# Re-timing the weight hi/lo splits over the last up-projection groups of the convolution FFN

A Trainium2 kernel in raw Bass, reviewed for correctness before it was run.

## The reference

~~~python
import jax, jax.numpy as jnp
from jax import lax
import numpy as np
D_MODEL = 2048
BATCH = 1
SEQ = 256
DEPTH = 1
CHUNK = 64
EPS = 1e-6
ATTN_HEADS = 16
ATTN_KV_HEADS = 2
ATTN_HEAD_DIM = 64
ATTN_GROUP = ATTN_HEADS // ATTN_KV_HEADS
ATTN_WIDTH = ATTN_HEADS * ATTN_HEAD_DIM
ATTN_KV_WIDTH = ATTN_KV_HEADS * ATTN_HEAD_DIM
WINDOW = 128
WINDOW_CHUNKS = WINDOW // CHUNK
HG_WIDTH = D_MODEL - ATTN_WIDTH
HG_EXPAND = 128
HG_HEADS = HG_WIDTH // HG_EXPAND
HG_KEY_DIM = HG_EXPAND
HG_VAL_DIM = HG_WIDTH // HG_HEADS
HG_KEY_WIDTH = HG_HEADS * HG_KEY_DIM
D_MIX = ATTN_WIDTH + HG_WIDTH
D_FF = 5632
CONV_WIDTH = 3
SPLIT_SIZES = (ATTN_WIDTH, ATTN_KV_WIDTH, ATTN_KV_WIDTH, HG_KEY_WIDTH, HG_KEY_WIDTH, HG_WIDTH, HG_WIDTH)
SPLIT_POINTS = tuple(int(s) for s in np.cumsum(SPLIT_SIZES)[:-1])
D_IN_PROJ = int(sum(SPLIT_SIZES))
kernel_name = "hybrid_swa_hgrn2_convffn"
def rms_norm(x, gain):
    xf = x.astype(jnp.float32)
    y = xf * lax.rsqrt(jnp.mean(xf * xf, axis=-1, keepdims=True) + EPS)
    return (y * gain.astype(jnp.float32)).astype(x.dtype)
def alibi_slopes(n_heads):
    return jnp.asarray(np.array([2.0 ** (-8.0 * (h + 1) / n_heads) for h in range(n_heads)], dtype=np.float32))
def sliding_window_attention(q, k, v, q_gain, k_gain, sinks):
    B, S = q.shape[0], q.shape[1]
    nc = S // CHUNK
    qc = rms_norm(q.reshape(B, nc, CHUNK, ATTN_KV_HEADS, ATTN_GROUP, ATTN_HEAD_DIM), q_gain)
    kc = rms_norm(k.reshape(B, nc, CHUNK, ATTN_KV_HEADS, ATTN_HEAD_DIM), k_gain)
    vc = v.reshape(B, nc, CHUNK, ATTN_KV_HEADS, ATTN_HEAD_DIM)
    def band(t):
        tp = jnp.pad(t, ((0, 0), (WINDOW_CHUNKS - 1, 0), (0, 0), (0, 0), (0, 0)))
        return jnp.concatenate([tp[:, j:j + nc] for j in range(WINDOW_CHUNKS)], axis=2)
    kb, vb = band(kc), band(vc)
    scores = jnp.einsum('bnqhgd,bnkhd->bnhgqk', qc, kb).astype(jnp.float32) * (ATTN_HEAD_DIM ** -0.5)
    chunk_idx = jnp.arange(nc)
    q_pos = chunk_idx[:, None] * CHUNK + jnp.arange(CHUNK)[None, :]
    k_pos = (chunk_idx[:, None] - (WINDOW_CHUNKS - 1)) * CHUNK + jnp.arange(WINDOW)[None, :]
    dist = jnp.abs(q_pos[:, :, None] - k_pos[:, None, :]).astype(jnp.float32)
    valid = k_pos >= 0
    slopes = alibi_slopes(ATTN_HEADS).reshape(ATTN_KV_HEADS, ATTN_GROUP)
    scores = scores - slopes[None, None, :, :, None, None] * dist[None, :, None, None, :, :]
    scores = jnp.where(valid[None, :, None, None, None, :], scores, -1e30)
    sink = jnp.broadcast_to(sinks.astype(jnp.float32).reshape(1, 1, ATTN_KV_HEADS, ATTN_GROUP, 1, 1),
                            scores.shape[:-1] + (1,))
    probs = jax.nn.softmax(jnp.concatenate([scores, sink], axis=-1), axis=-1)[..., :-1]
    out = jnp.einsum('bnhgqk,bnkhd->bnqhgd', probs.astype(vb.dtype), vb)
    return out.reshape(B, S, ATTN_WIDTH)
def hgrn2(q, f, i, g, lower_bound, norm_gain):
    B, S = q.shape[0], q.shape[1]
    nc = S // CHUNK
    out_dtype = q.dtype
    qf = jax.nn.silu(q.astype(jnp.float32))
    forget = lower_bound + (1.0 - lower_bound) * jax.nn.sigmoid(f.astype(jnp.float32))
    kf = 1.0 - forget
    log_f = jnp.log(forget)
    def to_chunks(t, d):
        return t.reshape(B, nc, CHUNK, HG_HEADS, d).transpose(1, 0, 3, 2, 4)
    xs = (to_chunks(qf, HG_KEY_DIM), to_chunks(kf, HG_KEY_DIM),
          to_chunks(log_f, HG_KEY_DIM), to_chunks(i.astype(jnp.float32), HG_VAL_DIM))
    causal = jnp.tril(jnp.ones((CHUNK, CHUNK), dtype=bool))
    def step(state, inp):
        q_c, k_c, lf_c, v_c = inp
        b = jnp.cumsum(lf_c, axis=-2)
        rel = b[..., :, None, :] - b[..., None, :, :]
        decay = jnp.exp(jnp.where(causal[:, :, None], rel, -jnp.inf))
        scores = jnp.einsum('bhtd,bhsd,bhtsd->bhts', q_c, k_c, decay)
        intra = jnp.einsum('bhts,bhsv->bhtv', scores, v_c)
        inter = jnp.einsum('bhtd,bhdv->bhtv', q_c * jnp.exp(b), state)
        b_last = b[..., -1:, :]
        new_state = (jnp.exp(b_last)[..., 0, :, None] * state
                     + jnp.einsum('bhsd,bhsv->bhdv', k_c * jnp.exp(b_last - b), v_c))
        return new_state, intra + inter
    state0 = jnp.zeros((B, HG_HEADS, HG_KEY_DIM, HG_VAL_DIM), jnp.float32)
    _, ys = lax.scan(step, state0, xs)
    o = ys.transpose(1, 0, 3, 2, 4).reshape(B, S, HG_HEADS, HG_VAL_DIM)
    o = rms_norm(o, norm_gain)
    o = o * jax.nn.silu(g.astype(jnp.float32)).reshape(B, S, HG_HEADS, HG_VAL_DIM)
    return o.reshape(B, S, HG_WIDTH).astype(out_dtype)
def conv_ffn(h, w_up, conv_w, conv_b, w_down):
    S = h.shape[1]
    u = h @ w_up
    up = jnp.pad(u, ((0, 0), (CONV_WIDTH - 1, 0), (0, 0)))
    u = sum(conv_w[j] * up[:, j:j + S] for j in range(CONV_WIDTH)) + conv_b
    a, b = jnp.split(u, 2, axis=-1)
    return (jax.nn.silu(a) * b) @ w_down
def setup_inputs(seed: int = 0) -> dict:
    key = jax.random.key(seed)
    ks = jax.random.split(key, 16)
    nrm = jax.random.normal
    return {
        "x": nrm(ks[0], (BATCH, SEQ, D_MODEL), jnp.float32),
        "attn_norm": 1.0 + 0.02 * nrm(ks[1], (DEPTH, D_MODEL), jnp.float32),
        "w_in": nrm(ks[2], (DEPTH, D_MODEL, D_IN_PROJ), jnp.float32) * D_MODEL ** -0.5,
        "q_norm": 1.0 + 0.02 * nrm(ks[3], (DEPTH, ATTN_HEAD_DIM), jnp.float32),
        "k_norm": 1.0 + 0.02 * nrm(ks[4], (DEPTH, ATTN_HEAD_DIM), jnp.float32),
        "attn_sinks": 0.5 * nrm(ks[5], (DEPTH, ATTN_HEADS), jnp.float32),
        "hg_lb_logits": 0.5 * nrm(ks[6], (DEPTH + 1, HG_KEY_WIDTH), jnp.float32),
        "hg_norm": 1.0 + 0.02 * nrm(ks[7], (DEPTH, HG_VAL_DIM), jnp.float32),
        "w_out": nrm(ks[8], (DEPTH, D_MIX, D_MODEL), jnp.float32) * D_MIX ** -0.5,
        "ffn_norm": 1.0 + 0.02 * nrm(ks[9], (DEPTH, D_MODEL), jnp.float32),
        "w_ffn_up": nrm(ks[10], (DEPTH, D_MODEL, 2 * D_FF), jnp.float32) * D_MODEL ** -0.5,
        "ffn_conv_w": nrm(ks[11], (DEPTH, CONV_WIDTH, 2 * D_FF), jnp.float32) * CONV_WIDTH ** -0.5,
        "ffn_conv_b": 0.01 * nrm(ks[12], (DEPTH, 2 * D_FF), jnp.float32),
        "w_ffn_down": nrm(ks[13], (DEPTH, D_FF, D_MODEL), jnp.float32) * D_FF ** -0.5,
    }
def reference(x, attn_norm, w_in, q_norm, k_norm, attn_sinks, hg_lb_logits, hg_norm, w_out,
              ffn_norm, w_ffn_up, ffn_conv_w, ffn_conv_b, w_ffn_down):
    lower_bounds = jnp.cumsum(jax.nn.softmax(hg_lb_logits.astype(jnp.float32), axis=0), axis=0)
    for l in range(DEPTH):
        h = rms_norm(x, attn_norm[l])
        p = h @ w_in[l]
        aq, ak, av, hq, hf, hi, hg = jnp.split(p, SPLIT_POINTS, axis=-1)
        attn_out = sliding_window_attention(aq, ak, av, q_norm[l], k_norm[l], attn_sinks[l])
        hg_out = hgrn2(hq, hf, hi, hg, lower_bounds[l], hg_norm[l])
        mix = jnp.concatenate([attn_out, hg_out], axis=-1)
        x = x + mix @ w_out[l]
        h = rms_norm(x, ffn_norm[l])
        x = x + conv_ffn(h, w_ffn_up[l], ffn_conv_w[l], ffn_conv_b[l], w_ffn_down[l])
    return x
_drawn_inputs = setup_inputs
def setup_inputs(seed=0):
    import zlib
    import numpy as np
    out = dict(_drawn_inputs(seed))
    spreads = {}
    factors = {'attn_norm': 3.967,
     'q_norm': 8.0,
     'k_norm': 8.0,
     'attn_sinks': 8.0,
     'hg_norm': 6.236,
     'ffn_norm': 11.593,
     'ffn_conv_b': 24.499}
    for name, (base, spread) in spreads.items():
        noise = np.random.default_rng([zlib.crc32(name.encode()), seed]).standard_normal(out[name].shape)
        drawn = base * np.exp(spread * noise) if base else spread * noise
        out[name] = __import__('jax').numpy.asarray(drawn.astype(out[name].dtype))
    for name, factor in factors.items():
        out[name] = (out[name] * factor).astype(out[name].dtype)
    return out
~~~

## The kernel before

This version passed the check below.

Parts that the change does not touch are left out, as marked.

~~~python
import concourse.bass as bass
from concourse import mybir
from contextlib import ExitStack
F32 = mybir.dt.float32
F32R = mybir.dt.float32r
I32 = mybir.dt.int32
ACT = mybir.ActivationFunctionType
ALU = mybir.AluOpType
AX = mybir.AxisListType.X
P = 128
D_MODEL, SEQ, CHUNK = 2048, 256, 64
EPS = 1e-6
HEADS, KV_HEADS, HEAD_DIM = 16, 2, 64
HG_HEADS, HG_DIM = 8, 128
D_FF, CONV = 5632, 3
KT = D_MODEL // P
KT_FF = D_FF // P
TT = SEQ // P
RING = 4
HALF_UNIT = 512
FREE = 1
BANK_PAIRS = 2
GC = 256
GT = 512
Q_GROUPS = HEADS * HEAD_DIM // GC
PAIRS = HG_HEADS // 2
COL_Q, COL_KV = 0, HEADS * HEAD_DIM
COL_HQ = COL_KV + 2 * KV_HEADS * HEAD_DIM
COL_HF = COL_HQ + HG_HEADS * HG_DIM
COL_HI = COL_HF + HG_HEADS * HG_DIM
COL_HG = COL_HI + HG_HEADS * HG_DIM
BLOCK = 4
LEVELS = [4, 8, 16, 32, 64]
MASKED_LEVELS = LEVELS[:-1]
NARROW = 32
NL = len(LEVELS)
HALF = P // 2
UP_GROUPS = D_FF // GC
UP_PAIRS = D_FF // GT
OUT_GROUPS = D_MODEL // GT
COLUMN_TILES = [slice(0, HALF), slice(HALF, P)]
NARROW_TILES = [slice(k, k + NARROW) for k in range(0, P, NARROW)]
CHUNKS = KT // 4
Q_F0 = 1 + Q_GROUPS
QUADS_OUT = KT // 8
Q_OUT = Q_F0 + 4 * PAIRS
Q_UP = Q_OUT + QUADS_OUT * OUT_GROUPS
Q_DOWN = Q_UP + 2 * UP_GROUPS
QUADRUPLES = KT_FF // 2
COLUMN_PAIRS = OUT_GROUPS // 2
PATTERNS = ["CCCCSSSSSSSSSSSSSSSSSc", "CcSSSSSSSSSDSSSSSSSSCc"]
KINDS = "".join(PATTERNS)
SEVENS = PATTERNS[0].count("S")
SEVEN_AT = [[at for at, kind in enumerate(pattern) if kind == "S"] for pattern in PATTERNS]
EIGHT_AT = [[at for at, kind in enumerate(pattern) if kind != "S"] for pattern in PATTERNS]
RESIDENT_SUMS = 14
PARKED_SUMS = SEVENS - RESIDENT_SUMS
THIRD_SUM_IN_DRAM = tuple(range(0, 17, 2))
LAST_PARKED_TURN = 8
FIRST_PARKED_TURN = LAST_PARKED_TURN - PARKED_SUMS + 1
SEVEN_ORDER = [*range(FIRST_PARKED_TURN), *range(RESIDENT_SUMS, SEVENS), *range(FIRST_PARKED_TURN, RESIDENT_SUMS)]
K_PAIR_AT = [[SEVEN_ORDER[SEVEN_AT[pair].index(at)] if at in SEVEN_AT[pair] else SEVENS + EIGHT_AT[pair].index(at)
              for at in range(QUADRUPLES)] for pair in range(COLUMN_PAIRS)]
ADDED_BEHIND = (23, "a")
MERGE_BEHIND = [(22, "a"), (43, "b")]
OLD_RING = 4
SLOTS = 4
SMALL_SLOT = SLOTS - 1
# ... lines 69 to 77 left out
SLOT_OF = slots_in_turn()
HI_SLOTS = 2
SUM_STEP = (3, 1)
FIRST_SUM_UNIT, SUM_PAUSE = 16, (30, 38)
SCRATCH = 1024
G_OUT = 0
G_UP = G_OUT + OUT_GROUPS
G_DOWN = G_UP + 2 * UP_GROUPS
KEYS = 2 * P
PENALTIES = 12
FAR = -1e34
ROW = P * 4
EXP_MAX = 2.0 ** 62
FORGET_MIN = 2.0 ** -63
def hybrid_layer(nc, x, attn_norm, w_in, q_norm, k_norm, sinks, lb_logits, hg_norm, w_out,
                 ffn_norm, w_up, conv_w, conv_b, w_down, out):
    ctx = ExitStack()
    with ctx:
        def sb(name, shape, dt=F32):
            return ctx.enter_context(nc.sbuf_tensor(name, shape, dt))
        def sem(name):
            return ctx.enter_context(nc.semaphore(name))
# ... lines 100 to 116 left out
        N_SMALL = 2 * HG_HEADS + 3 + 2 * KT
        N_CONV = 2 * D_FF // P
        N_COLS = N_SMALL + (1 + CONV) * N_CONV
# ... lines 120 to 131 left out
        X_GAIN = [0, KT]
        LB = 2 * KT
        Q_GAIN = LB + 2 * HG_HEADS
        K_GAIN = Q_GAIN + 1
        HG_GAIN = Q_GAIN + 2
        C_BIAS = N_SMALL
# ... lines 138 to 165 left out
        U = sb_at(place, "U", [P, 2, SEQ + 2])
        C = sb_at(place, "C", [P, 3, 2, SEQ])
# ... lines 168 to 170 left out
        FE = sb_at(place, "FE", [P, 2, SEQ])
        setup_place = list(place)
        QE = sb_at(place, "QE", [P, 2, SEQ])
        GE = sb_at(place, "GE", [P, TT, GC])
        OG = sb_at(place, "OG", [P, TT, 2, P])
        V = sb_at(place, "V", [P, TT, 2 * P])
        SG = sb_at(place, "SG", [P, 2 * SEQ])
        SQ = sb_at(place, "SQ", [P, 2 * SEQ])
        RS = sb_at(place, "RS", [P, 2 * SEQ])
        ST = sb_at(place, "ST", [P, 2, 3, P])
        shared = list(place)
        K = sb_at(place, "K", [P, 2, SEQ])
        LF = sb_at(place, "LF", [P, 2 * SEQ])
        B = sb_at(place, "B", [P, 2 * SEQ])
        XK = sb_at(place, "XK", [P, NL, 2 * SEQ])
        QB = sb_at(place, "QB", [P, 2 * SEQ])
        KB = sb_at(place, "KB", [P, 2 * SEQ])
        twice_centre = sb_at(place, "twice_centre", [P, 2 * SEQ // BLOCK])
        ahead_of_e = list(place)
        E = sb_at(place, "E", [P, NL + 1, 2, 2 * SEQ // 2])
# ... lines 191 to 196 left out
        QN = sb_at(place, "QN", [P, 2, SEQ])
        PR = sb_at(place, "PR", [P, 4, KEYS])
        top = sb_at(place, "top", [P, 4, TT])
        place = list(setup_place)
        PT = sb_at(place, "PT", [P, 2, 2, 2, 2, P])
# ... lines 202 to 217 left out
        sums_in_dram = nc.dram_tensor("s_parked", (P, PARKED_SUMS * 2 * 3 * P), F32)
# ... lines 219 to 228 left out
        u_sums = nc.dram_tensor("u_sums", (SEVENS * 3 * P, 2 * GT), F32)
        u_sums_v = u_sums.ap().rearrange("(n j p) (c m) -> n j p c m", j=3, p=P, m=GT)
        parked = nc.dram_tensor("x2_parked", (SEQ, D_MODEL), F32)
        parked_v = parked.ap().rearrange("(t p) n -> p t n", p=P)
        bank = [ctx.enter_context(nc.psum_tensor(f"bank{i}", [P, 512], F32)) for i in range(8)]
# ... lines 234 to 288 left out
        x2_parked, x2_back = sem("x2_parked"), sem("x2_back")
        down_loaded = {piece: [sem(f"down_loaded_{piece}{n}") for n in range(SLOTS)] for piece in "ab"}
        third_sum_loaded = [sem(f"third_sum_loaded{n}") for n in range(SMALL_SLOT)]
        four_loaded = {piece: [sem(f"four_loaded_{piece}{n}") for n in range(SMALL_SLOT)] for piece in "ab"}
        sums_of_block_made = sem("sums_of_block_made")
        sums_copied, sums_added = sem("sums_copied"), sem("sums_added")
# ... lines 295 to 312 left out
        X_BANKS = 7
# ... lines 314 to 326 left out
        IG_QUADS = [Q_F0 + 4 * j + c for j in range(PAIRS) for c in (2, 3)]
        OF_I, OF_G = slice(0, GC), slice(GC, 2 * GC)
        CROSS, WITHIN = slice(P, 2 * P), 2 * P
# ... lines 330 to 347 left out
        def pieces_of(q):
            return "abc" if is_seven(*divmod(q, QUADRUPLES)) else "ab"
        def piece_number(q, piece):
            return Q_DOWN * RING + sum(len(pieces_of(n)) for n in range(q)) + "abc".index(piece)
# ... lines 352 to 363 left out
        LAST_OLD = piece_number(OLD_RING - 1, "b")
# ... lines 365 to 374 left out
        def slot_of(q, piece, as_lo):
            if SLOT_OF[q] == SMALL_SLOT:
                return slot3["ab".index(piece)][as_lo][:, :, :]
            return slots[SLOT_OF[q]][as_lo][:, blocks_of(q, piece), :]
        def raw_of(q, piece):
# ... lines 380 to 413 left out
        SUMS_BACK_AT = [5, 6]
        X2_BACK_AT = [[15, 17, 19, 20], [14, 16, 18, 19]]
        FIRST_HALF, SECOND_HALF = slice(0, GT // 2), slice(GT // 2, GT)
        def last_half(pair):
            return bank_q5(pair)[:, FIRST_HALF]
        AS_MERGED = [(1, 0), (0, 0), (0, 1), (1, 1)]
        LAST_BANKS = [(b, t) for b in range(2) for t in range(TT)]
# ... lines 421 to 425 left out
        def _(sp):
# ... lines 427 to 470 left out
            with sp.Fori(0, OUT_GROUPS) as n:
                for c in range(QUADS_OUT):
                    for i in range(RING):
                        load_unit(n * QUADS_OUT + Q_OUT + c, i, w_out_v, 8 * c + 2 * i, 2, n * GT, GT)
            def load_wide(n, ab):
                for half in range(2):
                    for i in range(RING):
                        load_unit(n * 4 + Q_UP + 2 * ab + half, i, w_up_v, 8 * half + 2 * i, 2, n * GT + ab * D_FF, GT)
            with sp.Fori(0, UP_PAIRS - 1) as n:
                for ab in range(2):
                    load_wide(n, ab)
            load_wide(UP_PAIRS - 1, 0)
            for half in range(2):
                load_channels(Q_DOWN - 2 + half, w_up_v, D_FF + (UP_GROUPS - 2 + half) * GC)
            def fetch_sums(pair):
                if pair == 0:
                    sp.wait_ge(gated_lo, UP_GROUPS)
                    sp.wait_ge(sum_parked, 16 * PARKED_SUMS)
                else:
# ... lines 490 to 499 left out
            def load_old(q):
                for r, piece in enumerate("ab"):
                    unit = piece_number(q, piece)
                    sp.wait_ge(units_split, unit + 1)
                    sp.dma_start(raw[:, unit % RING, :], w_down_v[:, 2 * K_PAIR_AT[0][q] + r, out_both(0)])\
                        .then_inc(loaded[unit % RING], 16)
            def wait_for_slot(q, piece):
                before = raw_piece_before(q, piece)
                if before is not None:
                    wait_until_used(sp, before)
                elif SLOT_OF[q] == 2:
                    wait_until_used(sp, LAST_OLD - {"a": 3, "b": 1, "c": 0}[piece])
                elif SLOT_OF[q] == SMALL_SLOT and piece == "b":
                    wait_until_used(sp, LAST_OLD)
            def load_seven(pair, at):
# ... lines 515 to 528 left out
            def load_four(pair, at):
                q = q_of(pair, at)
                for r, piece in enumerate("ab"):
                    wait_for_slot(q, piece)
                    sp.dma_start(raw_of(q, piece).rearrange("p b m -> p (b m)"),
# ... lines 534 to 625 left out
        def _(act):
# ... lines 627 to 714 left out
            def copy_halves(quad, n, banks):
                act.wait_ge(units_used, (quad + 2) * RING)
                if n == 0:
                    act.wait_ge(k_normed, 1)
                elif n <= Q_GROUPS:
                    act.wait_ge(w_in_taken, n + 1)
                else:
# ... lines 722 to 825 left out
            def f_slot_of_next(j, quad, last=False):
                act.wait_ge(units_used, (quad + 1) * RING)
                for t in range(TT):
                    done = act.activation(V[:, t, :], bank_ig[j][t][:, OF_I], ACT.Identity, scale=ss[:, t:t + 1])
                done.then_inc(v_made, 1)
                act.wait_ge(silu_q, j + 1)
                act.wait_ge(negated, 1)
                for t in range(TT):
                    done = act.activation(SG[:, t * GC:(t + 1) * GC], bank_ig[j][t][:, OF_G], ACT.Exp,
                                          scale=neg_ss[:, t:t + 1])
                done.then_inc(sg_exp, 1)
                make_hi(quad + 1, 0)
                sigmoid_rest(j * 3 + 2)
                make_hi(quad + 1, 1)
                act.wait_ge(o_made, j + 1)
                for n in range(TT * 2):
                    done = act.activation(SQ[:, n * P:(n + 1) * P], bank_o[:, n * P:(n + 1) * P], ACT.Square,
                                          accum_out=o_ss[:, n:n + 1])
                done.then_inc(o_squared, 1)
                act.wait_ge(o_squared, j + 1)
                act.activation(o_ss[:, :], o_ss[:, :], ACT.Ln, scale=1.0 / HG_DIM, bias=eps[:, :])\
                    .then_inc(o_ln, 1)
                act.wait_ge(o_ln, j + 1)
                act.activation(o_ss[:, :], o_ss[:, :], ACT.Exp, scale=-0.5).then_inc(o_rs, 1)
                make_hi(quad + 1, 2)
                if not last:
                    copy_halves(quad, Q_GROUPS + 2 * j + 2, banks_f[j + 1])
                make_hi(quad + 1, 3)
            q_slot(0, Q_F0 + 1, attention_ends=True)
            for j in range(PAIRS - 1):
                i_slot(j, j * 4 + Q_F0 + 2)
                g_slot(j, j * 4 + Q_F0 + 3)
                f_slot_of_next(j, j * 4 + Q_F0 + 4)
                q_slot(j + 1, j * 4 + Q_F0 + 5)
            i_slot(PAIRS - 1, Q_OUT - 2)
            g_slot(PAIRS - 1, Q_OUT - 1)
            f_slot_of_next(PAIRS - 1, Q_OUT, last=True)
            hg_mix_hi(PAIRS - 1)
            def second_norm(n):
                act.wait_ge(groups_evacuated, G_OUT + n + 1 + BANK_PAIRS)
                c = slice(n * GT, (n + 1) * GT)
                for t in range(TT):
                    second_hi_round(n, t, (CHUNKS + n) * TT + t, bank[4 + t])
                for t in range(TT):
                    act.activation(squares[:, t, c], xt[:, t, c], ACT.Square,
                                   accum_out=ss_part[:, t, n:n + 1]).then_inc(x_squared, 1)
                act.dma_start(parked_v[:, :, c], xt[:, :, c]).then_inc(x2_parked, 16)
            for i in range(RING):
                make_hi(Q_OUT + 2, i)
            for n in range(1, OUT_GROUPS):
                make_hi(Q_OUT + 2 * n + 1, 0)
                second_norm(n - 1)
                for i in range(1, RING):
                    make_hi(Q_OUT + 2 * n + 1, i)
                for i in range(RING):
                    make_hi(Q_OUT + 2 * n + 2, i)
            make_hi(Q_UP + 1, 0)
            second_norm(OUT_GROUPS - 1)
            make_hi(Q_UP + 1, 1)
            act.wait_ge(x_summed, 2)
            for t in range(TT):
                inverse_rms(t, TT + t)
            act.preload_act_table_set("silu_and_others")
            make_hi(Q_UP + 1, 2)
            spread_row(1)
            make_hi(Q_UP + 1, 3)
            for i in range(RING):
                make_hi(Q_UP + 2, i)
            def last_tap(work, c_tile, ab, g):
                act.wait_ge(groups_evacuated, work + BANK_PAIRS + G_UP + 1)
                for c in range(2):
                    col = g * 2 + ab * (N_CONV // 2) + c
                    act.activation(C[:, c_tile, c, :], U[:, c, 2:SEQ + 2], ACT.Identity,
                                   scale=cols[:, col + conv_col(2):col + conv_col(2) + 1],
                                   bias=cols[:, col + C_BIAS:col + C_BIAS + 1]).then_inc(tap2, 1)
            def some_hi(quad, units):
                for i in units:
                    if quad < Q_DOWN + 2:
                        make_hi(quad, i)
            def a_work(g, work):
                quad = work + Q_UP + 3
                some_hi(quad, [0])
                if g > 1:
                    act.wait_ge(ab_made, g - 1 + FREE)
                last_tap(work, 2 * (g % 2), 0, g)
                some_hi(quad, [1])
                act.wait_ge(tap0, work * 2 + 2)
                a = C[:, 2 * (g % 2), :, :].rearrange("p c t -> p (c t)")
                act.activation(a, a, ACT.Silu).then_inc(silu_a, 1)
                some_hi(quad, [2, 3])
            def b_work(g, work):
                quad = work + Q_UP + 3
                some_hi(quad, [0])
                last_tap(work, 1, 1, g)
                some_hi(quad, [1, 2])
                act.wait_ge(ab_made, g + 1 + FREE)
                act.copy(gated[:, g * 2:g * 2 + 2, 0:SEQ], C[:, 1, :, :]).then_inc(gated_hi, 1)
                some_hi(quad, [3])
            def hi_of_sums(g):
                blocks = C[:, 1, :, :].rearrange("p c (t m) -> p (c t) m", t=TT)
                if g == 7:
                    act.wait_ge(x2_parked, 16 * OUT_GROUPS)
                if g > RESIDENT_SUMS:
                    act.wait_ge(sum_parked, 16 * (g - RESIDENT_SUMS))
                act.wait_ge(s_made, g + 1)
                act.copy(gated[:, 2 * g, P:2 * P], blocks[:, 0, :])
                act.copy(s_tiles[g][0][:, :, :], blocks[:, 1:4, :]).then_inc(s_rounded, 1)
            def park_sums(g):
                act.wait_ge(s_split, g + 1)
                act.dma_start(sums_in_dram_v[:, g - RESIDENT_SUMS, :, :], at_the_end.bitcast(F32))\
                    .then_inc(sum_parked, 16)
            for n in range(UP_PAIRS):
                for g in (2 * n, 2 * n + 1):
                    a_work(g, 2 * n + g)
                    if g - 1 in range(RESIDENT_SUMS, SEVENS) and g % 2 == 0:
                        park_sums(g - 1)
                for g in (2 * n, 2 * n + 1):
                    if g == UP_GROUPS - 1:
                        act.wait_ge(sum_parked, 16 * PARKED_SUMS)
                    b_work(g, 2 * n + g + 2)
                    if g - 1 in range(RESIDENT_SUMS, SEVENS) and g % 2 == 1:
                        park_sums(g - 1)
                    if g < SEVENS:
                        hi_of_sums(g)
            def hi_of(pair, at):
                q = q_of(pair, at)
                for piece in pieces_of(q):
                    if piece == "c":
                        act.wait_ge(sums_of_block_made, seven_of(pair, at) + 1)
                    else:
                        wait_for_down(act, q, piece)
                    if q == OLD_RING:
                        act.wait_ge(units_split, {"a": LAST_OLD - 3, "b": LAST_OLD - 1, "c": LAST_OLD}[piece] + 1 + RING)
                    elif q == OLD_RING + 1:
                        act.wait_ge(units_split, LAST_OLD + 1 + RING)
                        wait_until_used(act, {"a": LAST_OLD - 3, "b": LAST_OLD - 2, "c": LAST_OLD - 1}[piece])
                    else:
                        wait_until_used(act, hi_piece_before(q, piece))
                    act.copy(hi_slot(q, piece), raw_of(q, piece)).then_inc(units_hi, 1)
                    if (q, piece) in MERGE_BEHIND:
                        copy_partial(MERGE_BEHIND.index((q, piece)))
            def copy_partial(pair):
                wait_until_used(act, piece_number(q_of(pair, SEVEN_AT[pair][-1]), "c"))
                act.copy(partial, bank_p1(pair)[:, :]).then_inc(partial_copied, 1)
            for pair in range(COLUMN_PAIRS):
                for at in range(QUADRUPLES):
                    if q_of(pair, at) >= OLD_RING:
                        hi_of(pair, at)
                    if pair == 1 and at == 1:
                        act.wait_ge(out_added, 4)
                        act.dma_start(out_v[:, :, out_both(0)], x2[:, :, :]).then_inc(stored, 16)
            for n, (b, t) in enumerate(LAST_BANKS[:-1]):
                act.wait_ge(out_added, 4 + n + 1)
                act.dma_start(out_v[:, t, out_columns(1, b)], x2[:, t, b * GT:(b + 1) * GT]).then_inc(stored, 16)
            for n, half in enumerate((FIRST_HALF, SECOND_HALF)):
                c = out_columns(1, 1)
                act.wait_ge(out_added, 8 + n)
                act.dma_start(out_v[:, 1, c.start + half.start:c.start + half.stop],
                              x2[:, 1, GT + half.start:GT + half.stop]).then_inc(stored, 16)
            act.wait_ge(stored, 16 * (1 + len(LAST_BANKS) + 1))
        @block.vector
        def _(dve):
            def make_lo(quad, i):
                dve.wait_ge(units_hi, quad * RING + i + 1)
                dve.tensor_tensor(w_lo[:, i, :], raw[:, i, :], w_hi[:, i, :].bitcast(F32), ALU.subtract)\
                    .then_inc(units_split, 1)
            def evacuate(banks, n, units, dst):
                dve.wait_ge(units_used, units + RING)
                b0, b1 = banks
                dve.tensor_reduce(dst[:, 0, :], b0[:, :].rearrange("p (h t) -> p t h", h=2), AX, ALU.add)
                dve.tensor_reduce(dst[:, 1, :], b1[:, :].rearrange("p (h t) -> p t h", h=2), AX, ALU.add)\
                    .then_inc(u_summed, 1)
# ... lines 998 to 1299 left out
                        level_mask[:, l, :, :].rearrange("p t c -> p (t c)").bitcast(I32)
                        .rearrange("p (n w) -> p n w", w=w),
                        banks[b][:, at:at + P].rearrange("p (n w) -> p n w", w=w)).then_inc(st_written, 1)
                dve.wait_ge(st_written, (n + 1) * NL)
                dve.sem_inc(st_turn, 1)
                dve.copy_predicated(st, block_mask[:, :, :].rearrange("p t c -> p (t c)").bitcast(I32),
                                    banks[1][:, WITHIN:WITHIN + TT * P]).then_inc(st_made, 1)
            def g_slot(j, quad):
                make_lo(quad + 1, 0)
                make_lo(quad + 1, 1)
                gather_scores(j, 0)
                make_lo(quad + 1, 2)
                gather_scores(j, 1)
                make_lo(quad + 1, 3)
            def f_slot_of_next(j, quad, last=False):
                clamp(j * 3 + 2)
                make_lo(quad + 1, 0)
                dve.wait_ge(sg_made, j * 3 + 3)
                for t in range(TT):
                    last_of = dve.scalar_tensor_tensor(GE[:, t, :], bank_ig[j][t][:, OF_G], ss[:, t:t + 1],
                                                       SG[:, t * GC:(t + 1) * GC], ALU.mult, ALU.mult)
                last_of.then_inc(silu_g, 1)
                make_lo(quad + 1, 1)
                dve.wait_ge(o_rs, j + 1)
                dve.wait_ge(silu_g, j + 1)
                for t in range(TT):
                    for h in range(2):
                        n = t * 2 + h
                        last_of = dve.scalar_tensor_tensor(OG[:, t, h, :], bank_o[:, n * P:(n + 1) * P],
                                                           o_ss[:, n:n + 1], GE[:, t, h * P:(h + 1) * P],
                                                           ALU.mult, ALU.mult)
                last_of.then_inc(o_gated, 1)
                make_lo(quad + 1, 2)
                if not last:
                    take_halves(Q_GROUPS + 2 * j + 2, banks_f[j + 1], SG[:, :].rearrange("p (a t) -> p a t", a=2))
                make_lo(quad + 1, 3)
            q_slot(0, Q_F0 + 1, attention_ends=True)
            for j in range(PAIRS - 1):
                i_slot(j, j * 4 + Q_F0 + 2)
                g_slot(j, j * 4 + Q_F0 + 3)
                f_slot_of_next(j, j * 4 + Q_F0 + 4)
                q_slot(j + 1, j * 4 + Q_F0 + 5)
            i_slot(PAIRS - 1, Q_OUT - 2)
            g_slot(PAIRS - 1, Q_OUT - 1)
            f_slot_of_next(PAIRS - 1, Q_OUT, last=True)
            hg_mix_lo(PAIRS - 1)
            def add_to_x(group, units, n):
                dve.wait_ge(units_used, units + RING)
                c = bass.ds(n * GT, GT)
                for t in range(TT):
                    last = dve.tensor_tensor(xt[:, t, c], xt[:, t, c], pair_of(group)[t][:, :], ALU.add)
                last.then_inc(groups_evacuated, 1)
            def second_norm(n):
                for t in range(TT):
                    second_lo_round(n, t, (CHUNKS + n) * TT + t, bank[4 + t])
            for i in range(RING):
                make_lo(Q_OUT + 2, i)
            for n in range(1, OUT_GROUPS):
                add_to_x(G_OUT + n - 1, (Q_OUT + n * QUADS_OUT) * RING, n - 1)
                make_lo(Q_OUT + 2 * n + 1, 0)
                second_norm(n - 1)
                for i in range(1, RING):
                    make_lo(Q_OUT + 2 * n + 1, i)
                for i in range(RING):
                    make_lo(Q_OUT + 2 * n + 2, i)
            add_to_x(G_UP - 1, Q_UP * RING, OUT_GROUPS - 1)
            dve.memset(U[:, :, 0:2], 0.0).then_inc(u_cleared, 1)
            make_lo(Q_UP + 1, 0)
            second_norm(OUT_GROUPS - 1)
            dve.wait_ge(x_squared, 2 * TT + TT * OUT_GROUPS)
            dve.tensor_reduce(ss[:, :], ss_part[:, :, :], AX, ALU.add).then_inc(x_summed, 1)
            for i in range(1, RING):
                make_lo(Q_UP + 1, i)
            for i in range(RING):
                make_lo(Q_UP + 2, i)
            dve.wait_ge(row_made, 2)
            def some_lo(quad, units):
                for i in units:
                    if quad < Q_DOWN + 2:
                        make_lo(quad, i)
            def taps(work, c_tile, ab, g, quad):
                dst = U[:, :, 2:SEQ + 2]
                last_narrow = ab == 1 and g == UP_GROUPS - 2
                evacuate(banks_up[ab][g % 2], work, (Q_UP + 2 * (work // 2) + 2 - last_narrow) * RING, dst)
                some_lo(quad, [0])
                for tap, before, after in ((1, tap2, tap1), (0, tap1, tap0)):
                    for c in range(2):
                        col = g * 2 + ab * (N_CONV // 2) + c + conv_col(tap)
                        dve.wait_ge(before, work * 2 + c + 1)
                        dve.scalar_tensor_tensor(C[:, c_tile, c, :], U[:, c, tap:tap + SEQ],
                                                 cols[:, col:col + 1], C[:, c_tile, c, :],
                                                 ALU.mult, ALU.add).then_inc(after, 1)
                some_lo(quad, [1])
            def a_work(g, work):
                taps(work, 2 * (g % 2), 0, g, work + Q_UP + 3)
                some_lo(work + Q_UP + 3, [2, 3])
            def b_work(g, work):
                quad = work + Q_UP + 3
                taps(work, 1, 1, g, quad)
                dve.wait_ge(silu_a, g + 1)
                dve.wait_ge(tap0, work * 2 + 2)
                a = C[:, 2 * (g % 2), :, :].rearrange("p c t -> p (c t)")
                b = C[:, 1, :, :].rearrange("p c t -> p (c t)")
                dve.tensor_tensor(b, a, b, ALU.mult).then_inc(ab_made, 1)
                some_lo(quad, [2])
                dve.wait_ge(gated_hi, g + 1)
                dve.tensor_tensor(gated[:, g * 2:g * 2 + 2, SEQ:2 * SEQ], C[:, 1, :, :],
                                  gated[:, g * 2:g * 2 + 2, 0:SEQ].bitcast(F32), ALU.subtract)\
                    .then_inc(gated_lo, 1)
                if g < SEVENS:
                    sums_of_activations(g)
                some_lo(quad, [3])
            def sums_of_activations(g):
                blocks = C[:, 1, :, :].rearrange("p c (t m) -> p (c t) m", t=TT)
                a11, a21, a12, a22 = [blocks[:, n, :] for n in range(4)]
                dve.wait_ge(gated_lo, g + 1)
                dve.tensor_tensor(a22, a21, a22, ALU.subtract).then_inc(summed_step, 1)
                dve.wait_ge(summed_step, 3 * g + 1)
                dve.tensor_tensor(a21, a11, a21, ALU.subtract).then_inc(summed_step, 1)
                dve.wait_ge(summed_step, 3 * g + 2)
                dve.tensor_tensor(a11, a22, a11, ALU.subtract).then_inc(summed_step, 1)
                dve.wait_ge(summed_step, 3 * g + 3)
                dve.tensor_tensor(a12, a11, a12, ALU.add).then_inc(s_made, 1)
            def lo_of_sums(g):
                blocks = C[:, 1, :, :].rearrange("p c (t m) -> p (c t) m", t=TT)
                dve.wait_ge(s_rounded, g + 1)
                dve.tensor_tensor(gated[:, 2 * g, SEQ + P:2 * SEQ], blocks[:, 0, :],
                                  gated[:, 2 * g, P:2 * P].bitcast(F32), ALU.subtract)
                dve.tensor_tensor(s_tiles[g][1][:, :, :], blocks[:, 1:4, :],
                                  s_tiles[g][0][:, :, :].bitcast(F32), ALU.subtract).then_inc(s_split, 1)
            for n in range(UP_PAIRS):
                for g in (2 * n, 2 * n + 1):
                    a_work(g, 2 * n + g)
                for g in (2 * n, 2 * n + 1):
                    b_work(g, 2 * n + g + 2)
                    if g < SEVENS:
                        lo_of_sums(g)
            c0, c1 = slice(0, GT), slice(GT, 2 * GT)
            def free_the_banks(pair):
                wait_until_used(dve, piece_number(q_of(pair, SEVEN_AT[pair][-1]), "c"))
                dve.wait_ge(x2_back, 16 * 4 * (pair + 1))
                dve.tensor_tensor(x2[:, 0, c0], x2[:, 0, c0], bank_q5(pair)[:, :], ALU.add)
                dve.tensor_tensor(x2[:, 1, c0], x2[:, 1, c0], bank_q5(pair)[:, :], ALU.add).then_inc(banks_merged, 1)
                dve.wait_ge(partial_copied, pair + 1)
                dve.tensor_tensor(x2[:, 0, c1], x2[:, 0, c1], bank_p1(pair)[:, :], ALU.add).then_inc(banks_merged, 1)
                dve.tensor_tensor(partial, partial, bank_p6(pair)[:, :], ALU.add).then_inc(banks_merged, 1)
                dve.wait_ge(banks_merged, 4 * pair + 3)
                dve.tensor_tensor(partial_of_p7, partial, bank_p7(pair)[:, :], ALU.add).then_inc(banks_merged, 1)
            def rest_of_merge(pair):
                dve.wait_ge(banks_merged, 4 * pair + 4)
                dve.tensor_tensor(x2[:, 0, c0], x2[:, 0, c0], partial, ALU.subtract)
                dve.tensor_tensor(x2[:, 1, c1], x2[:, 1, c1], partial_of_p7, ALU.add)
                dve.tensor_tensor(x2[:, 1, c0], x2[:, 1, c0], partial_of_p7, ALU.subtract).then_inc(merged, 1)
            def split(q, piece):
                dve.wait_ge(units_hi, piece_number(q, piece) + 1)
                dve.tensor_tensor(lo_slot(q, piece), raw_of(q, piece), hi_slot(q, piece).bitcast(F32),
                                  ALU.subtract).then_inc(units_split, 1)
            def sums_of_weights(pair, at):
                q = q_of(pair, at)
                b12, b22, sum_2 = [raw_of(q, "b")[:, m, :] for m in range(3)]
                sum_3, sum_4 = [raw_of(q, "c")[:, m, :] for m in range(2)]
                wait_for_down(dve, q, "b")
                if third_sum_in_dram(q):
                    dve.wait_ge(third_sum_loaded[SLOT_OF[q]], third_sums_loaded(q))
                else:
                    before = raw_piece_before(q, "c")
                    if before is not None:
                        wait_until_used(dve, before)
                    elif SLOT_OF[q] == 2:
                        wait_until_used(dve, LAST_OLD)
                    dve.tensor_tensor(sum_3, sum_2, b12, ALU.subtract)
                dve.tensor_tensor(sum_4, sum_2, b22, ALU.add).then_inc(sums_of_block_made, 1)
            def lo_of(pair, at):
                q = q_of(pair, at)
                for piece in pieces_of(q):
                    if piece == "b" and is_seven(pair, at):
                        sums_of_weights(pair, at)
                        dve.wait_ge(sums_of_block_made, seven_of(pair, at) + 1)
                    split(q, piece)
# ... lines 1479 to 1505 left out
        def _(pe):
# ... lines 1507 to 1511 left out
            def turn_x(n, t):
# ... lines 1513 to 1515 left out
                if t == TT - 1:
                    last.then_inc(x_transposed, 1)
                elif n == 0:
                    last.then_inc(front_turned, 1)
            def second_norm(n):
# ... lines 1521 to 1567 left out
            def first_wide(half, i, banks, in_the_middle=None):
                pe.wait_ge(units_split, (Q_UP + half) * RING + i + 1 + RING)
                if i % 2 == 0:
                    high_wide(half, i, banks)
# ... lines 1572 to 1626 left out
            HIGH, LOW = slice(0, SEQ), slice(SEQ, 2 * SEQ)
# ... lines 1628 to 1902 left out
            for half in range(2):
                quad_wide(Q_UP + 2 + half, half, banks_up[1])
            with pe.Fori(1, UP_PAIRS - 1) as n:
                for ab in range(2):
                    pe.wait_ge(groups_evacuated, n * 4 + 2 * ab + G_UP)
                    for half in range(2):
                        quad_wide(n * 4 + 2 * ab + half + Q_UP, half, banks_up[ab])
            pe.wait_ge(groups_evacuated, (UP_PAIRS - 1) * 4 + G_UP)
            for half in range(2):
# ... lines 1912 to 1926 left out
            def four(pair, at):
                q = q_of(pair, at)
                for r, piece in enumerate("ab"):
                    pe.wait_ge(units_split, piece_number(q, piece) + 1 + RING)
                    for n, (b, t) in enumerate(AS_MERGED if pair == 1 and at == 0 and r == 0 else LAST_BANKS):
# ... lines 1932 to 1939 left out
            def last_by_banks(pair):
                at = QUADRUPLES - 1
                q = q_of(pair, at)
                def add(n, r, c=slice(0, GT), dst=None, start=False):
                    b, t = LAST_BANKS[n]
                    piece = "ab"[r]
                    pe.wait_ge(units_split, piece_number(q, piece) + 1 + RING)
                    w_hi_of, w_lo_of = hi_and_lo(q, piece, b)
# ... lines 1948 to 1980 left out
            for pair in range(COLUMN_PAIRS):
                for at in range(QUADRUPLES):
# ... lines 1983 to 1989 left out
                    if pair == 0 and at == QUADRUPLES - 1:
                        pe.wait_ge(gated_lo, UP_GROUPS)
                    if pair == 1 and at == SEVEN_AT[1][0]:
                        pe.wait_ge(out_added, 4)
                    if pair == 1 and at == QUADRUPLES - 1:
                        last_by_banks(pair)
                    elif is_seven(pair, at):
                        seven(pair, at)
                    else:
                        four(pair, at)
_INS = ["x", "attn_norm", "w_in", "q_norm", "k_norm", "attn_sinks", "hg_lb_logits", "hg_norm", "w_out",
        "ffn_norm", "w_ffn_up", "ffn_conv_w", "ffn_conv_b", "w_ffn_down"]
_LAYER = {"w_in", "w_out", "w_ffn_up", "ffn_conv_w", "w_ffn_down"}
def kernel(**inputs):
# ... lines 2004 to 2009 left out
    for name in _INS:
# ... lines 2011 to 2014 left out
        args.append(nc.dram_tensor(f"in_{name}_dram", a.shape, _mybir.dt.from_np(a.dtype),
                                   kind="ExternalInput").ap())
    out = nc.dram_tensor("out_dram", (SEQ, D_MODEL), _mybir.dt.float32, kind="ExternalOutput").ap()
# ... lines 2018 to 2021 left out
~~~

## The change

The change spreads the last up-projection quad and the two quads of early down-projection weights differently over the final four pieces of convolution work. The last full `w_up` quad is now split across both `a_work` calls of the last pair. The two `Q_DOWN` quads move one work later, into `b_work(20)` and `b_work(21)`. This takes splitting work off the path between the taps, so the last groups are evacuated and activated sooner, while the order of the units stays the same.

~~~diff
--- before.py
+++ after.py
@@ -902,20 +902,22 @@
                 for i in units:
                     if quad < Q_DOWN + 2:
                         make_hi(quad, i)
             def a_work(g, work):
-                quad = work + Q_UP + 3
-                some_hi(quad, [0])
+                last = g == UP_GROUPS - 1
+                quad = work + Q_UP + 3 - last
+                some_hi(quad, [2] if last else [0])
                 if g > 1:
                     act.wait_ge(ab_made, g - 1 + FREE)
                 last_tap(work, 2 * (g % 2), 0, g)
-                some_hi(quad, [1])
+                some_hi(quad, [3] if last else [1])
                 act.wait_ge(tap0, work * 2 + 2)
                 a = C[:, 2 * (g % 2), :, :].rearrange("p c t -> p (c t)")
                 act.activation(a, a, ACT.Silu).then_inc(silu_a, 1)
-                some_hi(quad, [2, 3])
+                if g < UP_GROUPS - 2:
+                    some_hi(quad, [2, 3])
             def b_work(g, work):
-                quad = work + Q_UP + 3
+                quad = work + Q_UP + 3 - (g >= UP_GROUPS - 2)
                 some_hi(quad, [0])
                 last_tap(work, 1, 1, g)
                 some_hi(quad, [1, 2])
                 act.wait_ge(ab_made, g + 1 + FREE)
@@ -1376,27 +1378,31 @@
             def some_lo(quad, units):
                 for i in units:
                     if quad < Q_DOWN + 2:
                         make_lo(quad, i)
-            def taps(work, c_tile, ab, g, quad):
+            def taps(work, c_tile, ab, g, quad, ahead, behind):
                 dst = U[:, :, 2:SEQ + 2]
                 last_narrow = ab == 1 and g == UP_GROUPS - 2
                 evacuate(banks_up[ab][g % 2], work, (Q_UP + 2 * (work // 2) + 2 - last_narrow) * RING, dst)
-                some_lo(quad, [0])
+                some_lo(quad, ahead)
                 for tap, before, after in ((1, tap2, tap1), (0, tap1, tap0)):
                     for c in range(2):
                         col = g * 2 + ab * (N_CONV // 2) + c + conv_col(tap)
                         dve.wait_ge(before, work * 2 + c + 1)
                         dve.scalar_tensor_tensor(C[:, c_tile, c, :], U[:, c, tap:tap + SEQ],
                                                  cols[:, col:col + 1], C[:, c_tile, c, :],
                                                  ALU.mult, ALU.add).then_inc(after, 1)
-                some_lo(quad, [1])
+                some_lo(quad, behind)
             def a_work(g, work):
-                taps(work, 2 * (g % 2), 0, g, work + Q_UP + 3)
-                some_lo(work + Q_UP + 3, [2, 3])
+                if g == UP_GROUPS - 1:
+                    taps(work, 2 * (g % 2), 0, g, work + Q_UP + 2, [1, 2, 3], [])
+                elif g == UP_GROUPS - 2:
+                    taps(work, 2 * (g % 2), 0, g, work + Q_UP + 3, [0], [])
+                else:
+                    taps(work, 2 * (g % 2), 0, g, work + Q_UP + 3, [0], [1, 2, 3])
             def b_work(g, work):
-                quad = work + Q_UP + 3
-                taps(work, 1, 1, g, quad)
+                quad = work + Q_UP + 3 - (g >= UP_GROUPS - 2)
+                taps(work, 1, 1, g, quad, [0], [1])
                 dve.wait_ge(silu_a, g + 1)
                 dve.wait_ge(tap0, work * 2 + 2)
                 a = C[:, 2 * (g % 2), :, :].rearrange("p c t -> p (c t)")
                 b = C[:, 1, :, :].rearrange("p c t -> p (c t)")
~~~

## The check

The check is the build for the chip, then a run in the instruction-level simulator with its race detector on. The run must end, and the outputs must be finite and agree with the reference within bounds. The ways it can end:

A. it passes
B. a data race: two accesses to the same memory (SBUF, PSUM or DRAM) that nothing orders, a PSUM bank conflict among them
C. a semaphore race: a wait that different increments can meet, or an increment or clear that is not ordered with a wait and can change what the wait sees
D. deadlock or hang: instructions wait on each other for ever, whether the build finds the cycle, the simulator stops, or the run times out
E. NaN or inf turns up in an output or on the way
F. wrong values: finite, but they differ from the reference by more than the check allows
G. a read of memory that was never written or still holds another tile's data, or an access out of bounds
H. the build refuses the kernel: no space, an operand or instruction that the hardware rules do not allow, or a check of the builder such as low-precision accumulation
I. the chip stops the program with an error

## The review, before the run

**Unit coverage.** `UP_GROUPS` is 22, so the changed works are 40 to 43.
- ACT: work 40 makes hi units 0 and 1 of quad `Q_UP+43`, and work 41 makes 2 and 3. Work 42 makes all of `Q_UP+44` and work 43 all of `Q_UP+45`.
- DVE: work 40 makes lo unit 0 and work 41 makes 1, 2, 3. Works 42 and 43 make the two `Q_DOWN` quads.
- Every unit is made once, in ascending order. `units_hi` and `units_split` therefore keep their meaning for SP, PE and the later `hi_of` and `split`.

**Deadlock.**
- In work 41 DVE waits for hi unit 3 before its taps. ACT makes that unit after `last_tap(41)`, which needs only `groups_evacuated`. The evacuation comes before those lo splits, so there is no cycle.
- Hi units of `Q_UP+43` need PE to have used `Q_UP+42`, which was split in work 39. PE needs works 38 and 39 evacuated, which also holds.
- `Q_UP+44` in work 42 needs `Q_UP+43` used, and that quad is fully split by work 41.
- `Q_UP+45` in work 43 needs the first down units used. The old order asked for them one work earlier, so this is weaker than before.
- `evacuate(43)` needs only `Q_UP+43` used.

**Cross-engine buffers.**
- `w_hi`, `w_lo` and `raw` are still guarded by unit counts.
- ACT's read of `U` in `last_tap` finishes before the next evacuation, because the taps wait on `tap2`.
- `C[:, 1]` is rewritten only after `groups_evacuated`, which follows DVE's waits on `gated_hi`.
- `C[:, 0]` and `C[:, 2]` are guarded by `ab_made`.

**The place that deserves least trust: `U` on DVE between works 40→41 and 41→42.** There is only one `U`. The last two `scalar_tensor_tensor` instructions of `taps` (tap 0, c = 0 and 1) read `U[:, c, 0:SEQ]`. The next `evacuate` overwrites `U[:, :, 2:SEQ+2]`.

Before the change an indirect chain ordered the two. ACT ran `act.wait_ge(tap0, work * 2 + 2)`, then Silu, then `some_hi(quad, [2, 3])`. DVE's `some_lo(..., [2, 3])` waited on those `units_hi` counts before it reached the next `evacuate`. So DVE knew its own tap 0 reads had completed.

Now `a_work(20)` and `a_work(21)` both have `behind == []`. After the last tap the next wait DVE meets is `dve.wait_ge(units_used, units + RING)` in `evacuate`.
- For work 41 the threshold is `(Q_UP+43)*RING`. Work 40 waited for the same value, so it adds no ordering.
- For work 42 it is `(Q_UP+44)*RING`, which says PE has used `Q_UP+42`. That does not depend on `tap0` of work 41.

The `tap1` waits cover only the tap 1 reads. Nothing waits for the tap 0 reads before `tensor_reduce` writes `U[:, 0, 2:]` and `U[:, 1, 2:]`. The `b_work` calls are safe, since they hold `dve.wait_ge(tap0, work * 2 + 2)`.

Whether the detector counts a write after a read on one engine is the open question. The kernel suggests it does.
- `sums_of_activations` waits on `gated_lo` before overwriting `C`, although only DVE's own earlier read needs that wait.
- Its first `summed_step` wait protects `a21`, which the previous instruction only read.

In-order streaming on the Vector engine would probably still give the right numbers, so a failure here would be a reported race and not wrong values.

**Shapes, numerics, space.** No operand shape, dtype, allocation or arithmetic changes.

A 0.29, B 0.62, C 0.02, D 0.04, E 0.005, F 0.01, G 0.005, H 0.005, I 0.005

Forecast: B

## The result

The version failed with a data race.

~~~text
RaceCondition: Single-core race (core 0)
WRITE(U_58) without proper synchronization with prior op READ(U_58) which is DVE instruction #1154, but this WRITE is only synchronized with DVE instructions through #1153.
Prior Instruction I-5464 : DVE TensorScalarPtr wait:S[tap1]>=81 out=[dt.float32@C_59_set:[[1536, 128], [1, 256]]] in=[dt.float32@U_58_set:[[516, 128], [1, 256]], dt.float32@cols_set+179:[[407, 128], [1, 1]], dt.float32@C_59_set:[[1536, 128], [1, 256]]] op0=AluOpType.mult reverse0=False op1=AluOpType.add reverse1=False apply_transpose=False is_tensor_scalar_addr=False is_scalar_tensor_tensor=True is_tensor_tensor_scan=False negate_second_output=False  update:S[tap0]++1
Current Instruction I-5468 : DVE TensorReduce wait:S[units_used]>=288 out=[dt.float32@U_58_set+2:[[516, 128], [1, 256]]] in=[dt.float32@bank6_set:[[512, 128], [1, 256], [256, 2]]] op=AluOpType.add axis=AxisListType.X 
~~~

## The repair

A later version passed the same check. Against the failing version:

~~~diff
--- before.py
+++ after.py
@@ -1388,25 +1388,28 @@
                     for c in range(2):
                         col = g * 2 + ab * (N_CONV // 2) + c + conv_col(tap)
                         dve.wait_ge(before, work * 2 + c + 1)
                         dve.scalar_tensor_tensor(C[:, c_tile, c, :], U[:, c, tap:tap + SEQ],
                                                  cols[:, col:col + 1], C[:, c_tile, c, :],
                                                  ALU.mult, ALU.add).then_inc(after, 1)
                 some_lo(quad, behind)
             def a_work(g, work):
                 if g == UP_GROUPS - 1:
+                    dve.wait_ge(tap0, work * 2)
                     taps(work, 2 * (g % 2), 0, g, work + Q_UP + 2, [1, 2, 3], [])
                 elif g == UP_GROUPS - 2:
                     taps(work, 2 * (g % 2), 0, g, work + Q_UP + 3, [0], [])
                 else:
                     taps(work, 2 * (g % 2), 0, g, work + Q_UP + 3, [0], [1, 2, 3])
             def b_work(g, work):
                 quad = work + Q_UP + 3 - (g >= UP_GROUPS - 2)
+                if g == UP_GROUPS - 2:
+                    dve.wait_ge(tap0, work * 2)
                 taps(work, 1, 1, g, quad, [0], [1])
                 dve.wait_ge(silu_a, g + 1)
                 dve.wait_ge(tap0, work * 2 + 2)
                 a = C[:, 2 * (g % 2), :, :].rearrange("p c t -> p (c t)")
                 b = C[:, 1, :, :].rearrange("p c t -> p (c t)")
                 dve.tensor_tensor(b, a, b, ALU.mult).then_inc(ab_made, 1)
                 some_lo(quad, [2])
                 dve.wait_ge(gated_hi, g + 1)
                 dve.tensor_tensor(gated[:, g * 2:g * 2 + 2, SEQ:2 * SEQ], C[:, 1, :, :],
~~~

## Which parts matter

Each of these was run through the same check:

- only the part of the repair at lines 1397 to 1397 (from `taps(work, 2 * (g % 2), 0, g, work + Q_UP + 2, [1, 2, 3], [])`) of the failing version: failed with a data race, as before
- only the part of the repair at lines 1404 to 1404 (from `taps(work, 1, 1, g, quad, [0], [1])`) of the failing version: failed with a data race, as before

## Why

**The fault.** There is a single buffer `U`. Each call of `taps` first writes it in `evacuate` (`dst = U[:, :, 2:SEQ + 2]`). The tap 1 and tap 0 instructions then read it, tap 0 as `U[:, c, 0:SEQ]`. The next call of `taps` writes it again. Both accesses are on DVE, but the message shows that the checker did not take program order on DVE as enough.

**What ordered them before.** In the `a_work` call of each work, ACT runs `act.wait_ge(tap0, work * 2 + 2)`, then Silu, then `some_hi(quad, [2, 3])`. DVE ran `some_lo(work + Q_UP + 3, [2, 3])` after its taps, and each `make_lo` waits on `units_hi`. When those waits passed, ACT had already seen tap 0 complete. DVE therefore learnt of its own reads' completion through ACT, before the next `evacuate`.

**What the change did.** Both of the last two `a_work` calls on DVE now pass `[]` as `behind`. In work 40, units 2 and 3 of quad `Q_UP+43` move into work 41. There ACT still makes them after the tap 0 wait of work 40. DVE splits them as `ahead`, which is after `evacuate`, so the ordering arrives on the wrong side of the write. After work 41 the first split on DVE is `make_lo(Q_UP+44, 0)`, which also follows `evacuate` of work 42.

**The message, counted out.**
- The prior instruction waits for `tap1>=81`. The code waits for `work * 2 + c + 1`, so work is 40 and c is 0. It reads 256 elements of `U` from offset 0.
- `Q_UP` is 29: `Q_F0` 5, plus 16, plus 8. `evacuate` of work 41 waits for `(29 + 42) * 4 + 4 = 288`, which is the message's `units_used>=288`. It writes 256 elements from offset 2.
- The two ranges share elements 2 to 255.
- Work 40's own `evacuate` waited for 288 too, so this wait adds nothing.
- DVE instruction #1153 is the last one known complete. That fits tap 1 for c = 1, which the tap 0 instruction for c = 1 waits for. #1154 is the tap 0 read itself.

**The repair.** It consists of two waits and both matter.
- `dve.wait_ge(tap0, work * 2)` in `a_work` for g = 21 is a wait for 82. Works 0 to 40 give 41 × 2 = 82 increments, so both tap 0 reads of work 40 have completed before `U` is overwritten.
- The same wait in `b_work` for g = 20 is a wait for 84, which covers works 0 to 41.

DVE issues those increments earlier in its own stream, so the waits cannot deadlock. They restore a real completion order and do not merely hide the report. No other line is touched, and the moved splits stay where the change put them.

The runs of parts agree. Either wait alone still fails with a data race. By the code, the wait for 82 alone leaves work 41 against 42, and the wait for 84 alone leaves work 40 against 41.

**Other boundaries.** The `b_work` calls keep `dve.wait_ge(tap0, work * 2 + 2)`. Earlier `a_work` calls keep units 2 and 3 behind the taps. Neither needed a repair.

**Not settled.** The messages of the partial runs are not printed, so which pair each one reported is inferred. What values the failing version would have produced is not run.

## On a chip

Harm on a chip is not shown. The Trainium skill's page "VectorE: DVE Perf Modes" reports measured stale reads for a same-engine read after a write with no semaphore, and says one intervening Vector instruction removes them. This case is a write after a read, which that page does not measure, and by the code one Vector instruction stands between each read and the write over it, so wrong data looks unlikely but is not excluded.

## The review in hindsight

The review was right in both cause and letter. The deciding step was to ask what DVE waits for between its last tap 0 read and the next `evacuate`, and to notice that the old order came indirectly: "DVE's `some_lo(..., [2, 3])` waited on those `units_hi` counts before it reached the next `evacuate`."

It then worked out the remaining wait, saw that work 40 had waited for the same value, and concluded "so it adds no ordering". The tool's `units_used>=288` is that threshold. Its line "The `tap1` waits cover only the tap 1 reads" fits the tool's "only synchronized with DVE instructions through #1153". It named both boundaries, 40→41 and 41→42, and the partial runs fit both being open.

The doubt it left was whether the detector counts a write after a read on one engine. Its evidence from `sums_of_activations`, whose `gated_lo` wait protects the part of `C` that the previous instruction only read, was sound and could have carried more weight than 0.62.

## What to carry to other kernels

When work is moved between pipeline steps, list the waits that go with it: a wait on another engine's semaphore may be the only thing telling an engine that its own earlier reads have finished. For each reused buffer, check that a completion wait stands between the last read and the next write, even when both are on the same engine, and that it comes before the write and not after it. Check every boundary the change touches; here two had lost their order, and repairing either one alone still failed.
